# A change to a kernel

A Trainium2 kernel in raw Bass. Each change is traced through the code before it is run; then its result is given, and at the end why.

## The inputs

From the reference program:

~~~python
D_MODEL = 1024
BATCH = 1
SEQ = 512
DEPTH = 1
DEC_BATCH = 8
DEC_SEQ = 4
PAST_LEN = 4096
PAGE_SIZE = 128
S5_WIDTH = D_MODEL // 2
S5_GROUP = 16
S5_GROUPS = S5_WIDTH // S5_GROUP
S5_STATE = 64
RET_HEADS = 4
RET_DK = D_MODEL // 8
RET_DV = D_MODEL // 8
RET_WIDTH = RET_HEADS * RET_DV
RET_CHUNK = 128
MIX_WIDTH = S5_WIDTH + RET_WIDTH
IN_WIDTH = S5_WIDTH + RET_HEADS * (2 * RET_DK + 2 * RET_DV)
IN_SPLITS = (S5_WIDTH,
             S5_WIDTH + RET_HEADS * RET_DK,
             S5_WIDTH + 2 * RET_HEADS * RET_DK,
             S5_WIDTH + 2 * RET_HEADS * RET_DK + RET_WIDTH)
D_FF = ((8 * D_MODEL // 3 + 255) // 256) * 256
N_MOD = 9
ROPE_BASE = 10000.0
EPS = 1e-6
kernel_name = 'hymba_s5_retnet_macaron_adaln_step'
~~~

The reference program's inputs, by name, type and shape:

~~~text
x_prompt: float32 [1, 512, 1024]
x_sample: float32 [8, 4, 1024]
state_ssm_re: float32 [1, 8, 32, 64]
state_ssm_im: float32 [1, 8, 32, 64]
state_ret: float32 [1, 8, 4, 128, 128]
c_prompt: float32 [1, 1024]
c_sample: float32 [8, 1024]
w_ada: float32 [1, 1024, 9216]
b_ada: float32 [1, 9216]
norm_ffn1: float32 [1, 1024]
ffn1_w_in: float32 [1, 1024, 5632]
ffn1_w_out: float32 [1, 2816, 1024]
norm_mix: float32 [1, 1024]
w_in_mix: float32 [1, 1024, 2560]
s5_lambda_re: float32 [1, 32, 64]
s5_lambda_im: float32 [1, 32, 64]
s5_log_dt: float32 [1, 32]
s5_b_re: float32 [1, 32, 64, 16]
s5_b_im: float32 [1, 32, 64, 16]
s5_c_re: float32 [1, 32, 16, 64]
s5_c_im: float32 [1, 32, 16, 64]
s5_d: float32 [1, 512]
s5_w_glu: float32 [1, 512, 1024]
w_out_mix: float32 [1, 1024, 1024]
norm_ffn2: float32 [1, 1024]
ffn2_w_in: float32 [1, 1024, 5632]
ffn2_w_out: float32 [1, 2816, 1024]
w_ada_final: float32 [1024, 2048]
b_ada_final: float32 [2048]
norm_final: float32 [1024]
~~~

## The kernel

This version passes the check below. Parts that the changes do not touch are left out, as marked.

~~~python
from contextlib import ExitStack, contextmanager
import numpy as np
import concourse.bass as bass
from concourse import mybir
F32, F32R = mybir.dt.float32, mybir.dt.float32r
ALU, ACT = mybir.AluOpType, mybir.ActivationFunctionType
P = 128
D_MODEL, SEQ, DEC_BATCH, DEC_SEQ, PAST_LEN = 1024, 512, 8, 4, 4096
D_FF = ((8 * D_MODEL // 3 + 255) // 256) * 256
EPS = 1e-6
DT = D_MODEL // P
HALVES = 2
HP, HS = SEQ // 2, DEC_BATCH * DEC_SEQ // 2
HALF = HP + HS
# ... lines 15 to 22 left out
ADA_BLOCKS, ADA_UNITS, ADA_N = 22, 4, 512
# ... lines 24 to 61 left out
    def step(self, ins):
        self.mark(ins)
        self.wait()
    @contextmanager
    def loop(self, start, end, per):
        before = self.base + self.k
# ... lines 68 to 72 left out
def build(nc, a):
    with ExitStack() as ctx:
        def sb(name, shape, dt=F32):
            return ctx.enter_context(nc.sbuf_tensor(name, shape, dt))
# ... lines 77 to 82 left out
        h_hi = sb("h_hi", [P, DT, HALVES, HALF], F32R)
        h_lo = sb("h_lo", [P, DT, HALVES, HALF], F32R)
# ... lines 85 to 92 left out
        sumsq, root = (sb(n, [P, HALVES, HALF]) for n in ("sumsq", "root"))
# ... lines 94 to 97 left out
        row = nc.sbuf_tensor("ada_row", [P, ADA_N], F32R)
# ... lines 99 to 121 left out
        norm_tmp, norm_out = (proj[:, n:n + DT].rearrange("p t (h c) -> p t h c", h=HALVES) for n in (DT, 0))
# ... lines 123 to 125 left out
        with ExitStack() as late:
            def lsb(name, shape):
                return late.enter_context(nc.sbuf_tensor(name, shape, F32))
            xs = lsb("xs", [P, 2, NT, DEC_BATCH, DEC_SEQ])
            vm = lsb("vm", [P, DEC_BATCH, DV])
            hsm = lsb("hsm", [P, HEADS, HS_N])
            h0 = lsb("h0", [P, 2, NT, DEC_BATCH])
        sb("et_region", [P, 2 * NT * SEG])
        with ExitStack() as life:
            ada_raw = [life.enter_context(nc.sbuf_tensor(f"ada_raw{u}", [P, 2, ADA_N], F32)) for u in range(ADA_UNITS)]
            ada_hi = [life.enter_context(nc.sbuf_tensor(f"ada_hi{u}", [P, 2, ADA_N], F32R)) for u in range(2)]
            ada_lo = [life.enter_context(nc.sbuf_tensor(f"ada_lo{u}", [P, 2, ADA_N], F32R)) for u in range(2)]
        with ExitStack() as life:
            def rsb(name, shape):
                return life.enter_context(nc.sbuf_tensor(name, shape, F32))
            bu = [rsb(f"bu{s}", [P, 2, 4, SEG]) for s in range(2)]
            z = [rsb(f"z{s}", [P, 2, 4, SEG]) for s in range(2)]
            xc = [rsb(f"xc{s}", [P, 2, 4, SEG]) for s in range(2)]
            lbs = rsb("lbs", [P, 2, 4, P])
            lcs = rsb("lcs", [P, 4, 2, 32])
            swap = rsb("swap", [P, TOK])
        with ExitStack() as life:
            def rsb(name, shape):
                return life.enter_context(nc.sbuf_tensor(name, shape, F32))
            ks = rsb("ks", [P, TOK])
            vt, kt = rsb("vt", [P, 5, DV]), rsb("kt", [P, 5, DK])
            sc = rsb("sc", [P, 10 * P])
            scs = rsb("scs", [NS, NS])
            hc = rsb("hc", [P, HC_N])
            s0, sn = rsb("s0", [P, DEC_BATCH, DV]), rsb("sn", [P, DEC_BATCH, DV])
            qm = rsb("qm", [P, DEC_BATCH, NS])
            on = rsb("on", [P, 5, DV])
# ... lines 158 to 163 stand in the diff
                return region[:, 2 * ADA_N * u:2 * ADA_N * (u + 1)].rearrange("p (k n) -> p k n", k=2)
            return ada_raw[u][:]
        rope = [t[:].rearrange("p h n -> p (h n)") for t in (sumsq, root)]
        vs = rope[0]
        acc = [ctx.enter_context(nc.psum_tensor(f"acc{s}", [P, 2, 512], F32)) for s in range(2)]
        pn = ctx.enter_context(nc.psum_tensor("pn", [P, 2, 512], F32))
        pa = ctx.enter_context(nc.psum_tensor("pa", [P, 512], F32))
        pt = ctx.enter_context(nc.psum_tensor("pt", [P, 512], F32))
        def prmv(name):
            return prm[:, PRM[name][0]:PRM[name][1]]
        def hcv(name):
            return hc[:, HC[name][0]:HC[name][1]]
        def hsv(h, name):
            return hsm[:, h, HS_C[name][0]:HS_C[name][1]]
        def prompt(t):
            return t[:, :, 0:HP]
        def sample(t):
            return t[:, :, HP:HALF]
        def sample4(t):
            return sample(t).rearrange("p h (b s) -> p h b s", s=DEC_SEQ)
        def per_seq(t):
            return t.rearrange("p (h b) -> p h b", h=2).unsqueeze(3).broadcast_to([P, 2, 4, DEC_SEQ])
        def flat(t):
            return t[:].rearrange("p h n -> p (h n)")
        def view4(t):
            return flat(t)[:, 0:4 * SEG].rearrange("p (t n) -> p t n", t=4)
        def view(t, n):
# ... lines 191 to 200 left out
        def ada_arrival(b, u):
            if isinstance(b, int) and b in (1, 2):
                return ada_early[b - 1][u], 16
            return ada_in[u], 16 if isinstance(b, int) and b == 0 else 16 * b - 16
        ada_hi_ready, ada_lo_ready, ada_used = sem("ada_hi_ready"), sem("ada_lo_ready"), sem("ada_used")
        ada_row_ready, ada_turned, mod_ready = sem("ada_row_ready"), sem("ada_turned"), sem("mod_ready")
        ada_row_hi, row_clear, sel_ready, zeros_ready = sem("ada_row_hi"), sem("row_clear"), sem("sel_ready"), sem("zeros_ready")
        prm_in, x_in, b_in, c_in = sem("prm_in"), sem("x_in"), sem("b_in"), sem("c_in")
# ... lines 209 to 211 left out
        squares = sem("squares")
# ... lines 213 to 241 left out
        eps_ready, table_done, pool_settled, dve_settled = (sem(n) for n in (
            "eps_ready", "table_done", "pool_settled", "dve_settled"))
        block = ctx.enter_context(nc.Block())
        @block.sync
        def _(sp):
# ... lines 247 to 262 left out
            def load_ada(b, u):
                if not isinstance(b, int) or b > 3:
                    sp.wait_ge(ada_lo_ready, (b - 1) * 4 + u + 1)
                elif b == 3:
                    sp.wait_ge(ada_lo_ready, u + 1)
                sp.dma_start(raw_of(b, u), a["ada"][b, u].rearrange("p (k n) -> p k n", k=2)).then_inc(ada_arrival(b, u)[0], 16)
            for u in range(ADA_UNITS):
                load_ada(0, u)
            sp.dma_start(x[:], a["x"].rearrange("p (t h n) -> p t h n", t=DT, h=2)).then_inc(x_in, 16)
# ... lines 272 to 349 left out
                sp.wait_ge(y_even, i + 1)
                sp.dma_start(a["y"][2 * i].rearrange("p (h n) -> p h n", h=2), x[:, 2 * i]).then_inc(stored, 16)
                sp.wait_ge(y_odd, i + 1)
                sp.dma_start(a["y"][2 * i + 1].rearrange("p (h n) -> p h n", h=2), x[:, 2 * i + 1]).then_inc(stored, 16)
            sp.wait_ge(stored, 16 * (2 + DT))
            sp.wait_ge(head_stored, 16 * 2 * HEADS + 16)
        @block.gpsimd
        def _(pool):
            st = Steps(pool, pool_step)
            def tt(out, in0, in1, op, moving=False):
                if moving:
                    pool.sem_inc(pool_settled, 1)
                return pool.tensor_tensor(out, in0, in1, op)
            def split_lo(pair, s, k):
                pool.wait_ge(hi_ready[s], pair + 1)
                tt(w_lo[s][:, 0:k], w_raw[s][:, 0:k], w_hi[s][:, 0:k].bitcast(F32), ALU.subtract).then_inc(lo_ready[s], 1)
            def split_pairs(phase, start=0):
                first, n, k = phase
                with pool.Fori(start, n) as i:
                    split_lo(i + first, 0, k)
                    split_lo(i + first, 1, k)
            def norm_lo(j):
                for i in range(DT // 2):
                    pool.wait_ge(h_hi_ready[0], DT // 2 * j + i + 1)
                    tt(prompt(h_lo[:, 2 * i]), prompt(norm_out[:, 2 * i]), prompt(h_hi[:, 2 * i]).bitcast(F32), ALU.subtract)\
                        .then_inc(h_lo_ready[0], 1)
            def normed_phase(j, phase):
                split_lo(phase[0], 0, phase[2])
# ... lines 378 to 387 stand in the diff
            split_pairs(DOWN[0])
            split_pairs(UP[1])
            split_pairs(DOWN[1])
            normed_phase(1, PROJ_U)
            pool.sem_inc(xi_ready, 2)
            def segment(ct, j):
                gi, b = 4 * ct + j, j % 2
                er, ei = et[:, 0, bass.ds(4 * ct, 4), :], et[:, 1, bass.ds(4 * ct, 4), :]
                pa_, pb_ = view4(h32[0]), view4(h32[1])
                pool.wait_ge(z_ready, gi + 1)
                pool.wait_ge(y_ready, gi + 1)
                pool.wait_ge(xi_ready, gi + 2)
                st.mark(tt(pa_, z[b][:, 0], ei, ALU.mult, moving=True))
                st.step(tt(pb_, z[b][:, 1], er, ALU.mult))
                tt(xc[b][:, 1], pa_, pb_, ALU.add).then_inc(xi_ready, 1)
            def rotate(m, swapped, ct, rotated):
                pool.wait_ge(swapped, ct + 1)
                tile = proj[:, m]
                st.mark(tt(tile, tile, rope[0], ALU.mult, moving=True))
                st.step(tt(swap[:], swap[:], rope[1], ALU.mult))
                tt(tile, tile, swap[:], ALU.add, moving=True).then_inc(rotated, 1)
            def channel_tile(ct, k_next):
                qa = 2 * ct + PROJ_REST[0]
                split_lo(qa, 1, DT)
                segment(ct, 0)
                split_lo(qa + 1, 0, DT)
                rotate(4 * ct + 4, qsw_ready, ct, qrot_ready)
                segment(ct, 1)
# ... lines 416 to 432 left out
            def spread_v(h):
                pool.wait_ge(kt_ready, h + 1)
                if not (isinstance(h, int) and h == 0):
# ... lines 436 to 438 left out
            def head(h, split_g=False, last=False):
                pool.wait_ge(mv_ready, h + 1)
                st.step(tt(hrstd[:], mv[:, :, 1:2], epsm[:, :, 0:1], ALU.add))
# ... lines 442 to 445 left out
                tt(h_lo[:, h + 4], tmp[1][:], h_hi[:, h + 4].bitcast(F32), ALU.subtract, moving=True).then_inc(r_lo_ready, 1)
                if split_g:
                    for m in (2 * h, 2 * h + 1):
                        pool.wait_ge(g_hi_ready, m + 1)
                        for n, part in ((HP, prompt), (HS, sample)):
                            at = 0 if part is prompt else SEQ
                            ins = tt(part(h_lo[:, m]), proj[:, m, at:at + 2 * n].rearrange("p (h n) -> p h n", h=2),
                                     part(h_hi[:, m]).bitcast(F32), ALU.subtract, moving=True)
                        ins.then_inc(g_lo_ready, 1)
            spread_v(0)
            with st.loop(0, HEADS // 2, 1) as h:
                head(h, split_g=True)
            for h in range(HEADS // 2, HEADS):
                head(h, last=(h == HEADS - 1))
            split_pairs(GLU, 1)
            split_pairs(OUT)
            normed_phase(2, UP[2])
            split_pairs(DOWN[2])
            split_pairs(UP[3])
            split_pairs(DOWN[3])
        @block.scalar
        def _(act):
            st = Steps(act, act_step)
            def copy(out, in_, scale=1.0):
                return nc.scalar.activation(out, in_, ACT.Copy, scale=scale)
            def split_hi(pair, s, k, first_use=False):
                act.wait_ge(raw_in[s], 16 * pair + 16)
                if not first_use:
                    act.wait_ge(acc_ready[s], pair)
# ... lines 475 to 483 stand in the diff
                    act.wait_ge(ada_turned, b)
                else:
                    act.wait_ge(row_clear, 1)
                copy(ada_row[0:2 * NC_], pa[0:2 * NC_, :]).then_inc(ada_row_hi, 1)
            act.wait_ge(prm_in, 16)
            copy(sel[:], prmv("sel")[0:64]).then_inc(sel_ready, 1)
            def clear_row(n):
                act.wait_ge(zeros_ready, n)
                copy(ada_row[0:64], view(tmp[1], ADA_N)[0:64]).then_inc(row_clear, 1)
            clear_row(1)
            act_c = h32[0][:, 0, 0:DT * NC_]
            nc.scalar.activation(act_c, prmv("c"), ACT.Silu).then_inc(silu_c, 1)
            act.wait_ge(silu_c, 1)
            copy(c_split[:, :, 0:NC_], act_c.rearrange("p (t n) -> p t n", n=NC_)).then_inc(c_hi_ready, 1)
            lam = prmv("lam").rearrange("p (a t) -> p a t", a=3)
            def s5_step_sizes():
                nc.scalar.activation(s5t[:, 0], lam[:, 2], ACT.Exp).then_inc(s5_exp, 1)
            def s5_trig_values():
                act.wait_ge(s5_angle, 1)
                nc.scalar.activation(s5r[:], s5t[:, 1], ACT.Exp)
                nc.scalar.activation(s5pow[:, 1, 0], s5t[:, 2], ACT.Sin)
                nc.scalar.activation(s5pow[:, 0, 0], s5t[:, 3], ACT.Sin).then_inc(s5_trig, 1)
            def norm_root(j):
                if j == 0:
                    nc.scalar.activation(hrstd[:, 0], eps_t[:], ACT.Sqrt)
                act.wait_ge(ms_ready, j + 1)
# ... lines 510 to 515 stand in the diff
                        ada_read(b - 1)
                    if (b, u) == (0, 1):
# ... lines 518 to 529 stand in the diff
            def odd_tile(m, out, in_):
                return nc.scalar.activation(prompt(out), prompt(in_), ACT.Identity, bias=mod[:, m[1], 0:1], scale=mod[:, m[0], 0:1])
            def norm_hi(j, sc, sh):
                for i in range(DT // 2):
                    done = DT // 2 * j + i + 1
                    even, odd = 2 * i, 2 * i + 1
                    def even_hi():
                        act.wait_ge(tile_ready[0], done)
                        copy(prompt(h_hi[:, even]), prompt(norm_out[:, even])).then_inc(h_hi_ready[0], 1)
                    if i == 0:
                        even_hi()
                        act.wait_ge(hs_ready, j + 1)
                        copy(h_hi[:, :, :, HP:HALF], hs32).then_inc(hs_hi_ready, 1)
                    act.wait_ge(scaled, 5 * j + i + 2)
                    odd_tile((odd + sc, odd + sh), norm_out[:, odd], norm_tmp[:, odd]).then_inc(tile_ready[1], 1)
                    if i:
                        even_hi()
                    act.wait_ge(tile_ready[1], done)
                    copy(prompt(h_hi[:, odd]), prompt(norm_out[:, odd])).then_inc(h_hi_ready[1], 1)
            def up(phase, block0, split=False):
                first = phase[0]
                def hidden(f, ada, first_use=False, k_next=DT, split=False):
                    pair = f + first
                    b = f + block0
                    if not split:
                        split_hi(pair, 1, DT)
                    if ada:
                        ada_split(b, 0)
# ... lines 558 to 567 left out
                    copy(hid_hi[:, f], h32[0][:]).then_inc(hid_hi_ready, 1)
# ... lines 569 to 593 left out
            copy(lb[:], pn[:].rearrange("p r (t n) -> p t r n", t=CT)).then_inc(lb_ready, 1)
# ... lines 595 to 601 left out
            norm_root(1)
# ... lines 603 to 610 left out
            def read_swapped(s):
                lower, upper = slice(0, P // 2), slice(P // 2, P)
                for to, from_ in ((lower, upper), (upper, lower)):
                    out_p, out_s = mixer_order(swap[to])
                    copy(out_p, prompt(acc[s][from_]))
                    ins = copy(out_s, sample(acc[s][from_]))
# ... lines 617 to 630 left out
            def stage(ct):
                for i in range(4):
                    r = slice(32 * i, 32 * i + 32)
                    ins = copy(lbs[r, :, i, :], lb[r, ct])
                ins.then_inc(staged, 1)
            def read_bu(ct, j):
# ... lines 637 to 639 left out
                copy(bu[j % 2][:], pn[:].rearrange("p r (t n) -> p r t n", t=4)).then_inc(bu_ready, 1)
            def channel_tile(ct, k_next, first=False, last=False):
# ... lines 642 to 645 left out
                copy(bus[:, :, bass.ds(4 * ct, 4), :],
# ... lines 647 to 657 left out
                copy(lcs[:], lc[:, bass.ds(4 * ct, 4)]).then_inc(lcs_staged, 1)
# ... lines 659 to 683 left out
            def copy_vk(h):
                if not (isinstance(h, int) and h == 0):
                    act.wait_ge(scores_ready, h)
                copy(vs, proj[:, 4 * h + 6]).then_inc(vs_ready, 1)
                copy(ks[:], proj[:, 4 * h + 5]).then_inc(ks_ready, 1)
            def read_vt(h):
                act.wait_ge(tv_ready, h + 1)
                copy(vt[:, 0:4], acc[1][:, 1].rearrange("p (t n) -> p t n", t=4)).then_inc(vt_ready, 1)
            def gelu(m):
# ... lines 693 to 695 left out
                copy(prompt(h_hi[:, m]), in_p)
                copy(sample(h_hi[:, m]), in_s).then_inc(g_hi_ready, 1)
            def head(h, vt_next=True, vk_next=True):
# ... lines 699 to 703 left out
                copy(h_hi[:, h + 4], tmp[1][:]).then_inc(r_hi_ready, 1)
# ... lines 705 to 715 left out
            def glu_tile(i, k_next):
                pair = i + GLU[0]
                if not (isinstance(i, int) and i == 0):
# ... lines 719 to 723 left out
                act.wait_ge(acc_free[1], pair + 1)
                copy(glu_hi[:, i], h32[0][:]).then_inc(m_hi_ready, 1)
            glu_tile(0, GLU[2])
            with act.Fori(1, GLU[1] - 1) as i:
                glu_tile(i, GLU[2])
            glu_tile(GLU[1] - 1, OUT[2])
            split_hi(OUT[0], 1, OUT[2])
            with act.Fori(1, OUT[1]) as i:
                split_hi(i + OUT[0], 0, DT)
                split_hi(i + OUT[0], 1, DT)
            split_hi(UP[2][0], 0, DT)
            split_hi(UP[2][0], 1, DT)
            norm_root(2)
            norm_hi(2, SC3, SH3)
            up(UP[2], 0, split=True)
            splits(DOWN[2])
            up(UP[3], 0)
            splits(DOWN[3])
            norm_root(3)
            for i in range(DT // 2):
                odd = 2 * i + 1
                act.wait_ge(scaled, 5 * 3 + i + 2)
                odd_tile((odd + SCF, odd + SHF), x[:, odd], norm_tmp[:, odd]).then_inc(y_odd, 1)
        @block.vector
        def _(dve):
            st = Steps(dve, dve_step)
            v = nc.vector
# ... lines 751 to 757 stand in the diff
            def read_mod(b):
                dve.wait_ge(ada_turned, b + 1)
                tt(mod[:, bass.ds(4 * b, 4), :], pt[:, 0:4 * SEL_N].rearrange("p (t n) -> p t n", n=SEL_N)[:, :, 0:NC_],
                   prmv("bias")[:, bass.ds(4 * b, 4)].unsqueeze(2).broadcast_to([P, 4, NC_]), ALU.add).then_inc(mod_ready, 1)
            def scale_mod(j, sc, blocks):
                dve.wait_ge(mod_ready, blocks)
                gain = prmv("gain")[:, DT * j:DT * j + DT].unsqueeze(2).broadcast_to([P, DT, NC_])
                st.step(v.scalar_tensor_tensor(out=mod[:, sc:sc + DT, :], in0=mod[:, sc:sc + DT, :], scalar=1.0, in1=gain,
                                               op0=ALU.add, op1=ALU.mult))
            def halve_gate(g_, blocks):
                dve.wait_ge(mod_ready, blocks)
                st.step(v.tensor_scalar(mod[:, g_:g_ + DT, :], mod[:, g_:g_ + DT, :], 0.5, None, ALU.mult))
            def norm_rstd(j):
                dve.wait_ge(root_ready, j + 1)
                st.mark(v.reciprocal(rms[:, 0:4], rms[:, 0:4]))
                st.step(v.reciprocal(rms[0:HS, 4:6], rms[0:HS, 4:6]))
                ident = prmv("ident")
                v.scalar_tensor_tensor(out=view4(tmp[0]), in0=rms[:, 0:4].unsqueeze(2).broadcast_to([P, 4, P]), scalar=float(D_MODEL),
                                       in1=ident.unsqueeze(1).broadcast_to([P, 4, P]), op0=ALU.mult, op1=ALU.mult)
                v.scalar_tensor_tensor(out=tmp[1][0:HS, :, 0:HS], in0=rms[0:HS, 4:6].unsqueeze(2).broadcast_to([HS, 2, HS]),
                                       scalar=float(D_MODEL), in1=ident[0:HS, 0:HS].unsqueeze(1).broadcast_to([HS, 2, HS]),
                                       op0=ALU.mult, op1=ALU.mult).then_inc(diag_ready, 1)
                dve.wait_ge(rstd_ready, j + 1)
            def norm_samples(sc, sh):
                rs = pn[:, :, HP:HALF].unsqueeze(1).broadcast_to([P, DT, HALVES, HS])
                st.step(tt(hs32, x[:, :, :, HP:HALF], rs, ALU.mult))
                by_seq = hs32.rearrange("p t h (b s) -> p t (h b) s", s=DEC_SEQ)
                scale, shift = (mod[:, n:n + DT, 1:NC_].unsqueeze(3).broadcast_to([P, DT, DEC_BATCH, DEC_SEQ]) for n in (sc, sh))
                st.step(tt(by_seq, by_seq, scale, ALU.mult))
                return tt(by_seq, by_seq, shift, ALU.add)
            steps = ((0,), (1,), (2, 3), (4, 5), (6, 7))
            def scaled_tiles(tiles):
                lo, n = tiles[0], len(tiles)
                tt(norm_tmp[:, lo:lo + n, :, 0:HP], x[:, lo:lo + n, :, 0:HP],
                   pn[:, :, 0:HP].unsqueeze(1).broadcast_to([P, n, HALVES, HP]), ALU.mult).then_inc(scaled, 1)
            def even_tile(j, m, out, sc, sh):
                dve.wait_ge(scaled, 5 * j + (1, 3, 4, 5)[m // 2])
                return v.tensor_scalar(prompt(out), prompt(norm_tmp[:, m]), mod[:, m + sc, 0:1], mod[:, m + sh, 0:1], ALU.mult, ALU.add)
            def norm(j, sc, sh, scaled_before=0):
                if not scaled_before:
                    norm_rstd(j)
                def odd_lo(m):
                    dve.wait_ge(h_hi_ready[1], DT // 2 * j + m // 2 + 1)
                    tt(prompt(h_lo[:, m]), prompt(norm_out[:, m]), prompt(h_hi[:, m]).bitcast(F32), ALU.subtract)\
                        .then_inc(h_lo_ready[1], 1)
                for n, tiles in enumerate(steps):
                    if n >= scaled_before:
                        scaled_tiles(tiles)
                    m = tiles[0]
# ... lines 807 to 812 left out
                    else:
                        dve.wait_ge(hs_hi_ready, j + 1)
                        tt(h_lo[:, :, :, HP:HALF], hs32, h_hi[:, :, :, HP:HALF].bitcast(F32), ALU.subtract).then_inc(hs_lo_ready, 1)
                odd_lo(DT - 1)
            def up(phase, block0, between=None):
                first = phase[0]
                def hidden(f, ada, turned=None):
                    pair = f + first
                    b = f + block0
                    if ada:
                        if not (isinstance(f, int) and f == 0):
# ... lines 824 to 826 left out
                        if not (isinstance(f, int) and f == 0):
# ... lines 828 to 835 left out
                    if not (isinstance(f, int) and f == 0):
# ... lines 837 to 840 left out
                    tt(hid_lo[:, f], h32[0][:], hid_hi[:, f].bitcast(F32), ALU.subtract).then_inc(hid_lo_ready, 1)
# ... lines 842 to 854 left out
            def residual(pair, s, m, gate_, square, last=False):
                dve.wait_ge(acc_ready[s], pair + 1)
                st.mark(v.scalar_tensor_tensor(out=prompt(x[:, m]), in0=prompt(acc[s]), scalar=mod[:, m + gate_, 0:1],
                                               in1=prompt(x[:, m]), op0=ALU.mult, op1=ALU.add))
# ... lines 859 to 861 left out
                st.step(tt(sample(x[:, m]), sample(x[:, m]), gs[s][:], ALU.add))
                if square:
                    st.step(tt(tmp[s][:], x[:, m], x[:, m], ALU.mult))
                    if not last:
                        st.step(tt(sumsq[:], sumsq[:], tmp[s][:], ALU.add))
            def residuals(phase, gate_, square, extra=None, extra_steps=0):
                if square:
                    st.step(v.memset(sumsq[:], 0.0))
# ... lines 870 to 872 left out
                        residual(i + phase[0], s, 2 * i + s, gate_, square)
                        if extra and s == 0:
                            extra(i)
                if square:
                    for s in range(2):
                        residual(n + phase[0], s, 2 * n + s, gate_, square, last=(s == 1))
                    dve.sem_inc(sumsq_ready, 1)
            v.memset(eps_t[:], EPS).then_inc(eps_ready, 1)
            v.memset(view(tmp[1], ADA_N), 0.0).then_inc(zeros_ready, 1)
            dve.wait_ge(c_hi_ready, 1)
            tt(c_split[:, :, NC_:2 * NC_], h32[0][:, 0, 0:DT * NC_].rearrange("p (t n) -> p t n", n=NC_),
               c_split[:, :, 0:NC_].bitcast(F32), ALU.subtract).then_inc(c_ready, 1)
            ada_lo_split(0, 0)
            ada_lo_split(0, 1)
            lam = prmv("lam").rearrange("p (a t) -> p a t", a=3)
            dve.wait_ge(s5_exp, 1)
            st.mark(tt(s5t[:, 1], lam[:, 0], s5t[:, 0], ALU.mult))
            st.step(tt(s5t[:, 2], lam[:, 1], s5t[:, 0], ALU.mult))
            magic = 1.5 * 2.0 ** 23
            st.step(v.tensor_scalar(s5t[:, 4], s5t[:, 2], float(1 / (2 * np.pi)), magic, ALU.mult, ALU.add))
            st.step(v.tensor_scalar(s5t[:, 4], s5t[:, 4], magic, None, ALU.subtract))
            for part in TWO_PI:
                st.step(v.scalar_tensor_tensor(out=s5t[:, 2], in0=s5t[:, 4], scalar=-part, in1=s5t[:, 2],
                                               op0=ALU.mult, op1=ALU.add))
            st.step(v.tensor_scalar(s5t[:, 2], s5t[:, 2], PI_LOW, -PI_LOW, ALU.min, ALU.max))
            st.step(v.tensor_scalar(s5t[:, 5], s5t[:, 2], -1.0, None, ALU.mult))
            st.step(tt(s5t[:, 3], s5t[:, 2], s5t[:, 5], ALU.max))
            v.tensor_scalar(s5t[:, 3], s5t[:, 3], -1.0, float(np.pi / 2), ALU.mult, ALU.add).then_inc(s5_angle, 1)
# ... lines 901 to 914 stand in the diff
            dve.sem_inc(scale1_ready, 1)
            pr, pi = s5pow[:, 0], s5pow[:, 1]
            t0, t1, t2, t3 = (s5t[:, n] for n in (4, 5, 6, 7))
            def unit_length(k):
                st.mark(tt(t0, pr[:, k], pr[:, k], ALU.mult))
                st.step(tt(t1, pi[:, k], pi[:, k], ALU.mult))
                st.step(tt(t0, t0, t1, ALU.add))
                st.step(v.tensor_scalar(t0, t0, -0.5, 1.5, ALU.mult, ALU.add))
                st.mark(tt(pr[:, k], pr[:, k], t0, ALU.mult))
                st.step(tt(pi[:, k], pi[:, k], t0, ALU.mult))
            def powers(ks_):
                dve.wait_ge(s5_trig, 1)
                for k in ks_:
                    if k:
                        st.mark(tt(t0, pr[:, k - 1], pr[:, k - 1], ALU.mult))
                        st.mark(tt(t1, pi[:, k - 1], pi[:, k - 1], ALU.mult))
                        st.step(tt(t2, pr[:, k - 1], pi[:, k - 1], ALU.mult))
                        st.mark(tt(pr[:, k], t0, t1, ALU.subtract))
                        st.step(v.tensor_scalar(pi[:, k], t2, 2.0, None, ALU.mult))
                    unit_length(k)
            norm(0, SC1, SH1, scaled_before=2)
            up(UP[0], 4, between=(lambda: powers(range(3)), lambda: powers(range(3, 8))))
            halve_gate(G1, 13)
            st.mark(tt(s5lam[:, 0], s5r[:], pr[:, 0], ALU.mult))
            st.step(tt(s5lam[:, 1], s5r[:], pi[:, 0], ALU.mult))
            st.mark(tt(t0, lam[:, 0], lam[:, 0], ALU.mult))
            st.mark(tt(t1, lam[:, 1], lam[:, 1], ALU.mult))
            st.step(v.tensor_scalar(t2, s5lam[:, 0], 1.0, None, ALU.subtract))
            st.step(tt(t0, t0, t1, ALU.add))
# ... lines 944 to 946 left out
            st.step(tt(t0, t0, t1, ALU.add))
# ... lines 948 to 950 left out
            st.step(tt(t0, t0, t1, ALU.subtract))
# ... lines 952 to 959 left out
            st.mark(tt(by_tile(h32[0]), by_tile(h32[0]), by_tile(root), ALU.subtract))
            st.mark(tt(by_tile(h32[1]), br, beta_i, ALU.mult))
            st.step(tt(by_tile(sumsq), bi, beta_r, ALU.mult))
            tt(by_tile(h32[1]), by_tile(h32[1]), by_tile(sumsq), ALU.add).then_inc(bbar_ready, 1)
            st.mark(v.memset(et[:, 0, :, 0:1], 1.0))
            st.step(v.memset(et[:, 1, :, 0:1], 0.0))
            def table(i):
                for k in range(7):
# ... lines 968 to 971 left out
                    u0, u1, u2, u3 = (view4(t)[:, :, 0:n] for t in (tmp[0], tmp[1], root, sumsq))
# ... lines 973 to 976 left out
                    st.mark(tt(o_r, u0, u1, ALU.subtract))
                    st.step(tt(o_i, u2, u3, ALU.add))
# ... lines 979 to 981 left out
            v.memset(view(tmp[1], ADA_N), 0.0).then_inc(zeros_ready, 1)
# ... lines 983 to 992 left out
            def read_y(ct, j):
                gi = 4 * ct + j
                dve.wait_ge(y_ready, gi + 3)
                v.scalar_tensor_tensor(out=proj[:, ct, SEG * j:SEG * (j + 1)], in0=proj[:, ct, SEG * j:SEG * (j + 1)],
                                       scalar=prm[:, bass.ds(ct + PRM["skip"][0], 1)], in1=pa[:, 0:SEG],
                                       op0=ALU.mult, op1=ALU.add).then_inc(y_used, 1)
            def segment(ct, j):
# ... lines 1000 to 1007 left out
                st.step(tt(z[b][:, 0], u0, u1, ALU.add))
# ... lines 1009 to 1011 left out
                st.step(tt(z[b][:, 1], u0, u1, ALU.subtract))
                for r in range(2):
                    for t in range(4):
                        first = 0.0 if j == 0 else carry[:, r, t:t + 1]
                        ins = v.tensor_tensor_scan(z[b][:, r, t], s5r[:, bass.ds(4 * ct + t, 1)].broadcast_to([P, SEG]),
                                                   z[b][:, r, t], first, ALU.mult, ALU.add)
# ... lines 1018 to 1022 left out
                tt(xc[b][:, 0], u0, u1, ALU.subtract).then_inc(xr_ready, 1)
                if j < 3:
# ... lines 1025 to 1030 left out
                    st.mark(tt(carry[:, 0], ct4[:, 0], ct4[:, 1], ALU.subtract))
                    st.step(tt(carry[:, 1], ct4[:, 2], ct4[:, 3], ALU.add))
# ... lines 1033 to 1037 left out
                elif not (isinstance(ct, int) and ct == 0):
# ... lines 1039 to 1053 left out
            def operands(h):
                dve.wait_ge(hc_in, 16 * h + 16)
                if not (isinstance(h, int) and h == 0):
# ... lines 1057 to 1071 left out
            def head_normed(h):
# ... lines 1073 to 1086 left out
                v.scalar_tensor_tensor(out=sn[:].rearrange("p (c b) v -> p c (b v)", c=2),
                                       in0=s0[:].rearrange("p (c b) v -> p c (b v)", c=2), scalar=hsv(h, "g4"), in1=acc[0][:],
                                       op0=ALU.mult, op1=ALU.add).then_inc(sn_ready, 1)
                dve.wait_ge(hrstd_ready, h + 1)
                for t in range(5):
                    rows = P if t < 4 else NS
                    src = pt[:, DV * t:DV * t + DV] if t < 4 else pa[0:NS, 0:DV]
                    ins = v.tensor_scalar(on[0:rows, t], src, mv[0:rows, t, 0:1], hrstd[0:rows, t], ALU.subtract, ALU.mult)
# ... lines 1095 to 1108 left out
            for s in range(DEC_SEQ):
# ... lines 1110 to 1114 left out
                st.mark(tt(w[0], w[0], w[1], ALU.subtract))
                st.step(tt(w[2], w[2], w[3], ALU.add))
                st.mark(tt(xs[:, 0, :, :, s], w[0], bus5[:, 0, :, :, s], ALU.add))
                st.step(tt(xs[:, 1, :, :, s], w[2], bus5[:, 1, :, :, s], ALU.add))
# ... lines 1119 to 1127 left out
            st.step(tt(u_s, u_s, pa[:, 0:CT * NS].rearrange("p (t n) -> p t n", t=CT), ALU.add))
# ... lines 1129 to 1136 left out
            def glu_tile(i, first=False):
# ... lines 1138 to 1145 left out
                tt(glu_lo[:, i], h32[0][:], glu_hi[:, i].bitcast(F32), ALU.subtract).then_inc(m_lo_ready, 1)
# ... lines 1147 to 1155 left out
            norm_rstd(3)
            st.step(norm_samples(SCF, SHF))
            st.step(v.tensor_copy(x[:, :, :, HP:HALF], hs32))
            for tiles in steps:
                scaled_tiles(tiles)
                m = tiles[0]
# ... lines 1162 to 1164 left out
        def _(pe):
            mm = nc.tensor.matmul
            def unit_of(pair, s, tiles, rhs, first_use=False, ready=None):
# ... lines 1168 to 1170 left out
                for n, t in enumerate(tiles):
                    if ready:
                        ready(t)
                    for part in range(2):
                        for c in range(2):
                            mm(acc[s][:, c, 0:HALF], w_hi[s][:, t], rhs(t)[part][:, c], start=(n == 0 and part == 0), stop=False)
                pe.wait_ge(lo_ready[s], pair + 1)
                for n, t in enumerate(tiles):
                    for c in range(2):
                        ins = mm(acc[s][:, c, 0:HALF], w_lo[s][:, t], rhs(t)[0][:, c], start=False, stop=(n == len(tiles) - 1))
                ins.then_inc(acc_ready[s], 1)
            def both_units(pair, k, ready, first_use=False):
                for s in range(2):
                    pe.wait_ge(hi_ready[s], pair + 1)
                    pe.wait_ge(lo_ready[s], pair + 1)
                    if not first_use:
                        pe.wait_ge(acc_free[s], pair)
                for t in range(k):
                    ready(t)
                    for s in range(2):
                        for n, (w, r) in enumerate(((w_hi[s], h_hi), (w_hi[s], h_lo), (w_lo[s], h_hi))):
                            for c in range(2):
                                ins = mm(acc[s][:, c, 0:HALF], w[:, t], r[:, t, c], start=(t == 0 and n == 0),
                                         stop=(t == k - 1 and n == 2))
                        if t == k - 1:
                            ins.then_inc(acc_ready[s], 1)
            def unit(pair, s, k, r_hi, r_lo, first_use=False, ready=None):
                unit_of(pair, s, range(k), lambda t: (r_hi[:, t], r_lo[:, t]), first_use, ready)
            def ada_unit(b, u):
# ... lines 1200 to 1206 stand in the diff
                ins.then_inc(ada_used, 1)
            def ada_turn(b):
                pe.wait_ge(ada_row_ready, b + 1)
                if not (isinstance(b, int) and b == 0):
                    pe.wait_ge(mod_ready, b)
                for t in range(4):
                    ins = mm(pt[:, SEL_N * t:SEL_N * (t + 1)], ada_row[0:64, P * t:P * (t + 1)], sel[:],
                             start=True, stop=True)
                ins.then_inc(ada_turned, 1)
            def normed(j):
                def ready(t):
                    if t == 0:
                        pe.wait_ge(hs_lo_ready, j + 1)
                    pe.wait_ge(h_lo_ready[t % 2], 4 * j + t // 2 + 1)
                return ready
            def counted(sem_, base):
                return lambda t: pe.wait_ge(sem_, base + t + 1)
            def mean_square(j):
                pe.wait_ge(sumsq_ready, j + 1)
                for h in range(HALVES):
                    for c in range(3):
                        cols = slice(P * c, min(P * (c + 1), HALF))
                        rows, at = (P, 2 * h + c) if c < 2 else (HS, 4 + h)
                        parts = [sumsq] if j == 0 else [sumsq, tmp[1]]
                        for n, part in enumerate(parts):
                            ins = mm(pn[0:rows, 0, HALF + at:HALF + at + 1], part[:, h, cols], prmv("mean")[:, 0:1],
                                     start=(n == 0), stop=(n == len(parts) - 1))
# ... lines 1234 to 1239 left out
            def up(phase, block0, j=None):
                first, n, k = phase
                def hidden(f, ada, first_use=False, ready=None, turned=None):
                    if ready:
                        both_units(f + first, k, ready, first_use)
                    else:
                        unit(f + first, 0, k, h_hi, h_lo)
                    if ada:
                        if not (isinstance(f, int) and f == 0):
# ... lines 1249 to 1253 left out
                    if not ready:
                        unit(f + first, 1, k, h_hi, h_lo)
                    if ada:
                        ada_unit(f + block0, 2)
                        ada_unit(f + block0, 3)
                ready = None if j is None else normed(j)
                if block0:
                    hidden(0, True, first_use=(first == 0), ready=ready)
                    with pe.Fori(1, 9) as f:
                        hidden(f, True)
                    hidden(9, False, turned=block0 + 8)
                    hidden(10, False)
                else:
                    hidden(0, False, ready=ready)
                    with pe.Fori(1, n) as f:
                        hidden(f, False)
            def down(phase):
                first, n, k = phase
                unit(first, 0, k, hid_hi, hid_lo, ready=counted(hid_lo_ready, HT * DOWN.index(phase)))
                unit(first, 1, k, hid_hi, hid_lo)
                with pe.Fori(1, n) as i:
                    unit(i + first, 0, k, hid_hi, hid_lo)
                    unit(i + first, 1, k, hid_hi, hid_lo)
            pe.wait_ge(prm_in, 16)
            pe.wait_ge(c_ready, 1)
            pe.wait_ge(c_hi_ready, 1)
            pe.wait_ge(sel_ready, 1)
            for u in range(4):
                ada_unit(0, u)
            def ada_block(b):
                ada_unit(b, 0)
                ada_unit(b, 1)
# ... lines 1286 to 1294 stand in the diff
            pe.wait_ge(bbar_ready, 1)
            for r in range(2):
                for t in range(CT):
                    ins = nc.tensor.transpose(pn[:, r, P * t:P * (t + 1)], flat(h32[r])[:, P * t:P * (t + 1)], prmv("ident"))
            ins.then_inc(bbar_turned, 1)
            up(UP[1], 13)
            down(DOWN[1])
            mean_square(1)
            both_units(PROJ_U[0], DT, normed(1))
            unit(PROJ_U[0] + 1, 0, DT, h_hi, h_lo)
            unit(PROJ_U[0] + 1, 1, DT, h_hi, h_lo)
            pe.sem_inc(y_ready, 2)
            def b_u(ct, j):
                pe.wait_ge(bu_ready, 4 * ct + (j + 1))
                for r in range(2):
                    for t in range(4):
                        ins = mm(pn[:, r, SEG * t:SEG * (t + 1)], lbs[:, r, t], proj[:, ct, SEG * j:SEG * (j + 1)],
                                 start=True, stop=True)
                ins.then_inc(b_done, 1)
            def c_x(ct, j):
                b = j % 2
                pe.wait_ge(xr_ready, 4 * ct + (j + 1))
                pe.wait_ge(xi_ready, 4 * ct + (j + 3))
                pe.wait_ge(y_used, 4 * ct + (j + 1))
                for t in range(4):
                    for r in range(2):
                        ins = mm(pa[32 * t:32 * t + 32, 0:SEG], lcs[:, t, r], xc[b][:, r, t], start=(r == 0), stop=(r == 1))
                ins.then_inc(y_ready, 1)
            def channel_tile(ct, first=False, last=False):
# ... lines 1324 to 1330 left out
                unit(qa, 0, DT, h_hi, h_lo)
# ... lines 1332 to 1334 left out
                unit(qa, 1, DT, h_hi, h_lo)
# ... lines 1336 to 1338 left out
                unit(qa + 1, 0, DT, h_hi, h_lo)
# ... lines 1340 to 1343 left out
                unit(qa + 1, 1, DT, h_hi, h_lo)
# ... lines 1345 to 1367 left out
            def front(h):
# ... lines 1369 to 1373 left out
                if not (isinstance(h, int) and h == 0):
# ... lines 1375 to 1378 left out
                if not (isinstance(h, int) and h == 0):
# ... lines 1380 to 1425 left out
            unit(GLU[0], 0, GLU[2], h_hi, h_lo, ready=counted(g_lo_ready, 0))
            back(HEADS - 1, last=True)
            unit(GLU[0], 1, GLU[2], h_hi, h_lo)
            with pe.Fori(1, GLU[1]) as i:
                unit(i + GLU[0], 0, GLU[2], h_hi, h_lo)
                unit(i + GLU[0], 1, GLU[2], h_hi, h_lo)
            def mixed(t):
                return (h_hi[:, t], h_lo[:, t]) if t >= CT else (glu_hi[:, t], glu_lo[:, t])
# ... lines 1434 to 1482 left out
def kernel(**inputs):
# ... lines 1484 to 1500 left out
    order = list(range(CT)) + [CT + HEADS * part + h for h in range(HEADS) for part in range(4)]
# ... lines 1502 to 1505 left out
    feeds["ada"] = tiled(wa, (4, 2, P), (ADA_BLOCKS, ADA_N), (3, 0, 2, 1, 4)).reshape(ADA_BLOCKS, 4, P, 2 * ADA_N)
# ... lines 1507 to 1553 left out
~~~

## The check

Each version is built for the chip and then run in the instruction-level simulator with its race detector on. The run must end, and the outputs must be finite and agree with the reference within bounds. A version can fail by a data race, a semaphore race, a deadlock, NaN or inf, wrong values, a read of memory that it has not written, or a refusal by the build. The simulator fills memory that was never written with NaN and refuses most reads of bytes that still belong to an earlier tile.

## Change 1, to the kernel above

~~~diff
--- before.py
+++ after.py
@@ -158,6 +158,11 @@
             sp_out = rsb("sp_out", [P, DV])
             xs_last = rsb("xs_last", [P, 2, NT, DEC_BATCH])
         sb("ada_region", [P, 2 * ADA_UNITS * 2 * ADA_N])
+        def split_of(b, u):
+            if isinstance(b, int) and b < 4:
+                return tuple(t[:].rearrange("p t h n -> p (t h n)")[:, 2 * ADA_N * u:2 * ADA_N * (u + 1)]
+                             .rearrange("p (k n) -> p k n", k=2) for t in (h_hi, h_lo))
+            return ada_hi[u % 2][:], ada_lo[u % 2][:]
         def raw_of(b, u):
             if isinstance(b, int) and b in (1, 2):
                 region = (et[:].rearrange("p r t n -> p (r t n)"), proj[:].rearrange("p t n -> p (t n)"))[b - 1]
@@ -378,10 +383,14 @@
                 split_lo(phase[0], 1, phase[2])
                 norm_lo(j)
                 split_pairs(phase, 1)
-            pool.wait_ge(squares, 2)
-            st.step(tt(sumsq[:], norm_tmp[:, 0], norm_tmp[:, 1], ALU.add))
-            for m in range(2, DT):
-                pool.wait_ge(squares, m + 1)
+            pool.wait_ge(x_in, 16)
+            for m in range(DT // 2, DT):
+                ins = tt(norm_tmp[:, m], x[:, m], x[:, m], ALU.mult)
+            st.step(ins)
+            st.step(tt(sumsq[:], norm_tmp[:, DT - 1], norm_tmp[:, DT - 2], ALU.add))
+            for m in range(DT - 3, -1, -1):
+                if m < DT // 2:
+                    pool.wait_ge(squares, DT // 2)
                 st.step(tt(sumsq[:], sumsq[:], norm_tmp[:, m], ALU.add))
             pool.sem_inc(sumsq_ready, 1)
             normed_phase(0, UP[0])
@@ -475,9 +484,11 @@
                 copy(w_hi[s][:, 0:k], w_raw[s][:, 0:k]).then_inc(hi_ready[s], 1)
             def ada_split(b, u):
                 act.wait_ge(*ada_arrival(b, u))
-                if not (isinstance(b, int) and b == 0 and u < 2):
+                if not (isinstance(b, int) and b < 4):
                     act.wait_ge(ada_used, 4 * b + (u - 1))
-                copy(ada_hi[u % 2][:], raw_of(b, u)).then_inc(ada_hi_ready, 1)
+                elif b:
+                    act.wait_ge(ada_used, 4 * b + (u - 3))
+                copy(split_of(b, u)[0], raw_of(b, u)).then_inc(ada_hi_ready, 1)
             def ada_read(b):
                 act.wait_ge(ada_used, 4 * b + 4)
                 if not (isinstance(b, int) and b == 0):
@@ -510,6 +521,9 @@
                 nc.scalar.activation(rms[:, 0:4], pn[:, 0, HALF:HALF + 4], ACT.Sqrt, bias=eps_t[:])
                 nc.scalar.activation(rms[0:HS, 4:6], pn[0:HS, 0, HALF + 4:HALF + 6], ACT.Sqrt, bias=eps_t[0:HS]).then_inc(root_ready, 1)
             for b in range(4):
+                if b == 3:
+                    act.wait_ge(eps_ready, 1)
+                    norm_root(0)
                 for u in range(ADA_UNITS):
                     ada_split(b, u)
                     if u == 0 and b:
@@ -518,12 +532,10 @@
                         s5_step_sizes()
                 if b == 0:
                     s5_trig_values()
-                if b in (1, 2):
+                if b == 1:
                     act.wait_ge(x_in, 16)
-                    for m in range(4 * b - 4, 4 * b):
+                    for m in range(DT // 2):
                         nc.scalar.activation(norm_tmp[:, m], x[:, m], ACT.Square).then_inc(squares, 1)
-            act.wait_ge(eps_ready, 1)
-            norm_root(0)
             ada_read(3)
             split_hi(UP[0][0], 0, DT, first_use=True)
             split_hi(UP[0][0], 1, DT, first_use=True)
@@ -751,7 +763,8 @@
             tt = v.tensor_tensor
             def ada_lo_split(b, u):
                 dve.wait_ge(ada_hi_ready, 4 * b + (u + 1))
-                tt(ada_lo[u % 2][:], raw_of(b, u), ada_hi[u % 2][:].bitcast(F32), ALU.subtract).then_inc(ada_lo_ready, 1)
+                hi, lo = split_of(b, u)
+                tt(lo, raw_of(b, u), hi.bitcast(F32), ALU.subtract).then_inc(ada_lo_ready, 1)
             def row_lo(b):
                 dve.wait_ge(ada_row_hi, b + 1)
                 tt(ada_row[32:32 + 2 * NC_], pa[0:2 * NC_, :], ada_row[0:2 * NC_].bitcast(F32), ALU.subtract).then_inc(ada_row_ready, 1)
@@ -901,14 +914,15 @@
             ada_lo_split(0, 2)
             ada_lo_split(0, 3)
             for b in range(1, 4):
+                if b == 3:
+                    norm_rstd(0)
+                    for tiles in steps[:2]:
+                        scaled_tiles(tiles)
                 for u in range(ADA_UNITS):
                     ada_lo_split(b, u)
                     if u == 0:
                         row_lo(b - 1)
                 read_mod(b - 1)
-            norm_rstd(0)
-            for tiles in steps[:2]:
-                scaled_tiles(tiles)
             row_lo(3)
             read_mod(3)
             scale_mod(0, SC1, 4)
@@ -1200,7 +1214,7 @@
                 pe.wait_ge(ada_lo_ready, 4 * b + (u + 1))
                 if u == 0 and not (isinstance(b, int) and b == 0):
                     pe.wait_ge(ada_row_ready, b)
-                for w, part in ((ada_hi[u % 2], 0), (ada_lo[u % 2], 1)):
+                for part, w in enumerate(split_of(b, u)):
                     for k in range(2):
                         ins = mm(pa[0:2 * NC_, :], c_split[:, 2 * u + k], w[:, k],
                                  start=(u == 0 and part == 0 and k == 0), stop=(u == 3 and part == 1 and k == 1))
@@ -1286,9 +1300,10 @@
                 ada_turn(b - 1)
                 ada_unit(b, 2)
                 ada_unit(b, 3)
-            for b in range(1, 4):
-                ada_block(b)
+            ada_block(1)
+            ada_block(2)
             mean_square(0)
+            ada_block(3)
             ada_turn(3)
             up(UP[0], 4, j=0)
             down(DOWN[0])
~~~

### Trace

1. The diff, hunk by hunk.
 - `split_of(b, u)`: for integer b < 4 it returns flat slices of `h_hi` and `h_lo`; otherwise `ada_hi[u % 2]`, `ada_lo[u % 2]`.
 - Pool: it squares tiles 4..7 of `x` into `norm_tmp`, then sums 7 down to 0 into `sumsq`; semaphores `x_in`, `squares`, `sumsq_ready`.
 - Act `ada_split`: new `ada_used` thresholds and a new target.
 - Act loop: `norm_root(0)` moves ahead of block 3; only tiles 0..3 are squared, at b = 1.
 - DVE `ada_lo_split`: new operands. `norm_rstd(0)` and two `scaled_tiles` move ahead of block 3.
 - PE `ada_unit`: weights come from `split_of`. `mean_square(0)` moves between `ada_block(2)` and `ada_block(3)`.

2. Bounds and operands. HALF = 256 + 16 = 272, so `h_hi` has 8*2*272 = 4352 elements per partition. Slot u covers 1024u to 1024u+1023; the last ends at 4095 and fits. Each view is [P, 2, 512], matching `raw_of`. `h_hi` and `h_lo` are F32R like the old targets, `hi.bitcast(F32)` is applied to an AP, and `w[:, k]` indexes an AP. PE reads SBUF and writes PSUM `pa`. All are legal.

3. Could other live data share `h_hi` or `h_lo` during blocks 0..3? Lines 85 to 121 are left out. Names used in that window (`c_split`, `sel`, `s5t`, `s5pow`, `s5r`, `mod`, `rms`, `eps_t`) are also used during or after `up(UP[0])`, when `h_hi` and `h_lo` hold the normed input, for example `powers` writing `s5t[:, 4..6]`. They must be elsewhere. The early raw blocks are in `et` and `proj`. Nothing printed collides.

4. Slot reuse on Act. Unit (b,u) raises `ada_used` to 4b+u+1. Slot u in block b was last read by unit (b-1,u), value 4b+u-3.
 The line is `act.wait_ge(ada_used, 4 * b + (u - 3))`: (1,0) waits 1, (2,1) waits 6, (3,3) waits 12. Each equals the last reader exactly. Block 0 has four fresh slots and needs no wait. Block 4 uses `ada_hi[0]` for the first time and waits 15, which is more than enough.
 PE completes matmuls in program order (the Trainium skill's TensorE page), so the count covers both the hi and lo reads.

5. Slot reuse on DVE. `lo` in `h_lo` is overwritten after `dve.wait_ge(ada_hi_ready, 4 * b + (u + 1))`. That increment follows Act's `ada_used` wait, which follows the PE read of the same u. DVE's earlier read of the hi slot precedes `ada_lo_ready`, hence the PE unit, hence Act's overwrite. Ordered both ways.

6. Handover of `h_hi` and `h_lo` to norm 0. Act's `norm_hi(0)` comes after `ada_read(3)`, which waits `ada_used` 16, the last read of slot 3. Pool's `norm_lo(0)` waits `h_hi_ready[0]`, set by Act after that. DVE writes `h_lo` in `norm(0)` only after `row_lo(3)`, which waits `ada_row_hi` 4, incremented at the end of `ada_read(3)`. All three writers are behind the PE reads.

7. Pool's new squares. Only m = 7 goes through `st.step(ins)`; m = 4, 5, 6 carry no increment. Is the read of `norm_tmp[:, 6]` ordered?
 The Trainium skill's GPSIMD page warns that a consecutive Pool instruction may read stale bytes that a different core wrote. Here every operand is elementwise on the same partitions, so core k reads only partitions core k wrote. Core k runs its shares in sequence, and the queue is strict FIFO. The semaphore on m = 7 therefore trails the earlier three on each core. `head` with `split_g` likewise puts one increment on the second of two tensor_tensors whose results PE then reads. The wait inside `st.step` closes it.

8. Pool's sum. First `norm_tmp[7] + norm_tmp[6]`, then m = 5, 4, 3, 2, 1, 0: eight tiles, each once. At m = 3..0 it waits `squares` 4; Act increments it four times, m = 0..3, at b = 1. Any value under 4 leaves Pool waiting, and no more increments exist. `x` is guarded by `pool.wait_ge(x_in, 16)` against one DMA. Shapes are [P, 2, 272] for `x[:, m]`, `norm_tmp[:, m]` and `sumsq`. The step count grows by one, but `Steps` carries its own count.

9. Memory of `norm_tmp`. It is `proj[:, 8:16]`, each tile 544 wide, so it begins at element 4352. Raw block 2 occupies `proj` elements 0..4095. Pool may write while that DMA lands without overlap. DVE's `scaled_tiles` overwrites tiles 0 and 1 after `root_ready`, which follows `ms_ready`, `sumsq_ready` and Pool's final read.

10. Is there a wait cycle from moving `mean_square(0)`? By engine:
 - PE finishes `ada_block(2)`: units (2,0..3) need `ada_lo_ready` 9..12 and `ada_row_ready` 2; `ada_turn(1)` needs `mod_ready` 1. DVE supplies these in b = 1 and b = 2 before `norm_rstd(0)`; `ada_turned` 2 then lets `read_mod(1)` pass.
 - PE enters `mean_square(0)`: `sumsq_ready` 1 comes from Pool, which needs only `x` and the squares of b = 1.
 - Act, done with (2,3), waits `eps_ready`, then `ms_ready`. Row 1 was read at (2,0), so PE's `ada_block(2)` does not need Act beyond that point.
 - DVE at b = 3 waits `root_ready`, writes the diagonals, increments `diag_ready`, waits `rstd_ready`. Lines 1234 to 1239 of `mean_square` are left out; the visible counterparts match this handshake.
 All three then enter block 3 in step.

11. Block 3 itself. Act: (3,0), then `ada_read(2)` with `ada_used` 12, already reached, and `ada_turned` 2. DVE: (3,0), then `row_lo(2)`, giving `ada_row_ready` 3. PE unit (3,0) waits `ada_lo_ready` 13 and `ada_row_ready` 3. `ada_turn(2)` needs `mod_ready` 2 from `read_mod(1)`. `ada_read(3)` needs `ada_turned` 3, and `ada_turn(3)` needs `ada_row_ready` 4 and `mod_ready` 3 from `read_mod(2)`. No cycle. SP's `load_ada(3, u)` needs only `ada_lo_ready` u+1.

12. Earlier block 0. Act now issues (0,2) and (0,3) without waiting for PE, then `s5_trig_values` waits `s5_angle`. DVE reaches that after `ada_lo_split(0,1)` and `s5_exp`, set at (0,1). It closes.

13. PSUM while moved. `mean_square(0)` and the reciprocal-root broadcast use `pn`; block 2's sums wait in `pa`, turns go to `pt`. Each is its own tensor of whole 2 KiB banks. `scaled_tiles` reads `pn` while PE works in `pa` and `pt`. The later `pn` reads in `norm(0)` still precede the `bbar_ready` transposes, because that increment is later on DVE.

14. Scratch moved earlier. `norm_rstd(0)` writes `tmp[1]`, which Act read in `clear_row(1)` for zeros. DVE waits `root_ready`, later on Act's FIFO, so that read is done. The first Sqrt into `hrstd[:, 0]` still follows `eps_ready`.

15. Weighing. No fault found. The riskiest new access is the staging of blocks 0..3 in `h_hi`/`h_lo` before norm 0 writes there; `act.wait_ge(ada_used, 4 * b + 4)` in `ada_read(3)` closes it. Residual doubt lies in the left-out lines of `mean_square` and of the SP queue. The forecast is a pass.

Verdict before the run: it passes the check (chance of passing: 88 in 100).

### Result

The version passed the check.

## Why change 1 passed

A near version read memory that it had not written, or went out of bounds:

~~~text
RuntimeError: Attempt to read data for sbuf tensor x (id: 6) accessed memory that's uninitialized
~~~

From that version to this one:

~~~diff
--- before.py
+++ after.py
@@ -384,4 +384,5 @@
                 norm_lo(j)
                 split_pairs(phase, 1)
+            pool.wait_ge(x_in, 16)
             for m in range(DT // 2, DT):
                 ins = tt(norm_tmp[:, m], x[:, m], x[:, m], ALU.mult)
~~~

The place where this change most easily breaks is Pool's new first reading of `x`. In the earlier kernel Pool's sum read no `x`, only `norm_tmp` and its own running sum in `sumsq`. `pool.wait_ge(squares, 2)` put it behind Act's squares, and Act had itself waited `act.wait_ge(x_in, 16)`. Now Pool squares tiles 4 to 7 directly, before any wait on `squares`, so that indirect order to the load no longer covers it.

`pool.wait_ge(x_in, 16)` restores it: SP's load of `x` ends with `.then_inc(x_in, 16)`, and the Trainium skill's DMA page states that only the full 16 means all data has landed.

The near version differs by that one line and stopped with a read of `sbuf tensor x` that is uninitialized. The message names no instruction, but the reader is very likely `tt(norm_tmp[:, m], x[:, m], x[:, m], ALU.mult)`, since Act's squares keep their own wait. The deciding rule is that a reader on another queue must be ordered behind the load's completion, for example by its own wait on the load's semaphore or by a wait on an engine that had itself waited for it; it comes from the code and that page.

The later sum is ordered separately. Tiles 7 to 4 are Pool's own results behind `st.step(ins)`, and `pool.wait_ge(squares, DT // 2)` asks for 4, exactly the increments Act makes for tiles 0 to 3.

On a chip. No chip run of this version is shown, and a pass in the simulator leaves that open.

The trace in hindsight. The pass was foreseen for sound reasons. Step 8 decided it: it noted that `x` is guarded by `pool.wait_ge(x_in, 16)` against one DMA, and the near run shows that guard is needed. Step 15 instead ranked the staging in `h_hi` and `h_lo` as riskiest; steps 4 to 6 close that with correct counts. Step 3 inferred the placement of buffers declared on left-out lines, step 10 assumed the left-out handshake inside `mean_square`, and steps 7 and 8 relied on the left-out body of `Steps`. The simulator's pass settles those doubts for the check only.

To carry over. When work that reads a DMA-loaded tile moves to another engine, check that this engine waits on the load's own semaphore, or on an engine that had itself waited for it, before its first read, because the wait it relied on through the former engine's results may no longer come first.
